# A change to a kernel

A Trainium2 kernel in raw Bass. Each change is traced through the code before it is run; then its result is given, and at the end why.

## The inputs

From the reference program:

~~~python
D_MODEL = 1024
BATCH = 1
SEQ = 512
DEPTH = 1
CTX_LEN = 256
GRID_W = 64
D_MIX = D_MODEL
RW_WIDTH = D_MIX // 2
RW_HEAD = 64
RW_HEADS = RW_WIDTH // RW_HEAD
DECAY_LORA = 64
AAA_LORA = 64
MLA_WIDTH = D_MIX - RW_WIDTH
MLA_HEADS = 8
QK_NOPE = 64
QK_ROPE = 32
QK_DIM = QK_NOPE + QK_ROPE
V_HEAD = MLA_WIDTH // MLA_HEADS
Q_LORA = 384
KV_LORA = 256
AXIS_DIM = QK_ROPE // 2
ROPE_THETA = 10000.0
Q_BLOCK = 128
NORM_EPS = 1e-6
LNX_EPS = 64e-5
ATTN_SCALE = QK_DIM ** -0.5
N_SHIFT = 3 * RW_WIDTH + 2 * DECAY_LORA + 2 * AAA_LORA
MLA_LAT = Q_LORA + KV_LORA + QK_ROPE
D_IN = N_SHIFT + RW_WIDTH + MLA_LAT + MLA_WIDTH
SPLITS = (N_SHIFT, N_SHIFT + RW_WIDTH, N_SHIFT + RW_WIDTH + MLA_LAT)
DEPTH_2 = 4
N_MIXERS = 3
HEAD_DIM = 64
MIX_WIDTH = D_MODEL
A_HEADS = 16
A_KV_HEADS = 4
A_GROUP = A_HEADS // A_KV_HEADS
A_IN = A_HEADS * HEAD_DIM + 2 * A_KV_HEADS * HEAD_DIM + MIX_WIDTH
B_HEADS = MIX_WIDTH // HEAD_DIM
WIN_H = 8
WIN_W = 16
C_HEADS = MIX_WIDTH // (2 * HEAD_DIM)
def setup_inputs(seed=0):
    out = dict(first_inputs(seed))
    for name, value in second_inputs(seed + 1).items():
        if name != "x":
            out[name + "_2"] = value
    return out
def setup_inputs(seed=0):
    import zlib
    import numpy as np
    out = dict(_drawn_inputs(seed))
    spreads = {}
    factors = {'ada_b': 3.98,
     'norm_g': 3.642,
     'rw_w2': 8.0,
     'rw_a0': 8.0,
     'rw_kk': 7.687,
     'rw_ka': 8.0,
     'rw_lnx_g': 8.0,
     'rw_lnx_b': 8.0,
     'mla_q_norm_g': 8.0,
     'mla_kv_norm_g': 8.0,
     'mla_w_uq': 4.961,
     'norm_g_2': 8.0,
     'ada_b_2': 7.901,
     'a_q_g_2': 8.0,
     'a_k_g_2': 8.0,
     'b_q_g_2': 8.0,
     'b_k_g_2': 8.0,
     'b_rpb_2': 8.0,
     'c_q_g_2': 8.0,
     'c_k_g_2': 8.0,
     'c_lam_q1_2': 64.0,
     'c_lam_k1_2': 64.0,
     'c_lam_q2_2': 7.788,
     'c_lam_k2_2': 22.007,
     'c_subln_g_2': 8.0}
    for name, (base, spread) in spreads.items():
        noise = np.random.default_rng([zlib.crc32(name.encode()), seed]).standard_normal(out[name].shape)
        drawn = base * np.exp(spread * noise) if base else spread * noise
        out[name] = jnp.asarray(drawn.astype(out[name].dtype))
    for name, factor in factors.items():
        out[name] = (out[name] * factor).astype(out[name].dtype)
    return out
~~~

## The kernel

This version passes the check below. Parts that the changes do not touch are left out, as marked.

~~~python
import math
from dataclasses import dataclass
from contextlib import ExitStack, contextmanager
import numpy as np
import concourse.bass as bass
from concourse import mybir
F32 = mybir.dt.float32
ALU = mybir.AluOpType
ACT = mybir.ActivationFunctionType
AX = mybir.AxisListType.X
P = 128
D = 1024
KT = D // P
SEQ, CTX = 512, 256
XT, CT = SEQ // P, CTX // P
NT = XT + CT
TOK = SEQ + CTX
GRID = 64
EPS = 1e-6
WCOLS = 512
RW = 512
HEAD = 64
PAIRS = RW // P
CH = 64
# ... lines 25 to 27 left out
SHIFT_TILES = N_SHIFT // P
Q_LORA, KV_LORA, QK_ROPE, QK_NOPE = 384, 256, 32, 64
QK = QK_NOPE + QK_ROPE
MH = 8
# ... lines 32 to 37 left out
PARAMS = [("c", 8), ("c_ctx", 8), ("c_2", 8), ("c_ctx_2", 8), ("ada_b", 24), ("norm_g", 8),
# ... lines 39 to 46 left out
MASKS = ["up", "low", "up_i", "low_i"] + [f"up{m}" for m in LEVELS] + [f"low{m}" for m in LEVELS] + ["eye"]
# ... lines 48 to 64 left out
    inv = (10000.0 ** (-np.arange(0, axis, 2, dtype=np.float32) / np.float32(axis))).astype(np.float32)
    tok = np.arange(SEQ)
    row, col = (tok // GRID).astype(np.float32), (tok % GRID).astype(np.float32)
# ... lines 68 to 74 left out
    both = np.stack([c, s]).reshape(2, NT, P, 4 * n)
    return np.ascontiguousarray(both.transpose(2, 0, 1, 3))
def shape_window():
    col, key = np.arange(P) % QCOLS, np.arange(KCOLS)[None]
# ... lines 79 to 84 left out
def wide(ap, axis, n):
    a = ap.unsqueeze(axis)
    shape = list(a.shape)
    shape[axis] = n
    return a.broadcast_to(shape)
QCOLS, KCOLS, SPAN = 16, 32, 48
# ... lines 91 to 96 left out
    def tick(self, n=1):
        self.count += n
        return self.sem, n
    def now(self):
        return self.sem, self.count
    def at(self, n):
        return self.sem, self.base + n
# ... lines 104 to 109 left out
        self.through = []
# ... lines 111 to 131 left out
        dst = self.slots[self.sent % self.SLOTS][:, 0:rows * width].rearrange("p (k n) -> p k n", k=rows)
        sync.dma_start(dst, src).then_inc(self.loaded[self.sent % self.SLOTS].sem, 16)
        self.sent += 1
    def get(self, eng, again=None):
        n = self.next if again is None else again
        if again is None:
            self.next += 1
        _, rows, width = self.chunks[n]
        eng.wait_ge(self.loaded[n % self.SLOTS].sem, 16 * (n // self.SLOTS + 1))
        return self.slots[n % self.SLOTS][:, 0:rows * width].rearrange("p (k n) -> p k n", k=rows)
# ... lines 142 to 148 left out
        self.psum = self.stack.enter_context(nc.psum_tensor("psum", [P, 8 * 512], F32))
# ... lines 150 to 152 left out
    def counter(self, name):
        if name not in self.counters:
            self.counters[name] = Counter(self.stack.enter_context(self.nc.semaphore(name)))
        return self.counters[name]
    def bank(self, i, n=1):
        return self.psum[:, 512 * i:512 * (i + n)]
# ... lines 159 to 163 left out
            def local(name, shape):
                return st.enter_context(self.nc.sbuf_tensor(f"{name}_{self.stages}", shape, F32))
# ... lines 166 to 233 left out
    last = {}
# ... lines 235 to 243 left out
        last[v] = done
# ... lines 245 to 251 left out
def mod_operands(pr, dve, silu_w, pick, block, step, chunks=1):
# ... lines 253 to 259 left out
    at = 2 * (chunks - 1 - c)
# ... lines 261 to 269 left out
        last = pe.matmul(ps[:, n * f:n * f + n], rows[:, P * f:P * f + P], pick[:, :], start=True, stop=True)
# ... lines 271 to 276 left out
def begin_stage(pr, out_t, bias_col, g_col):
    multiplied, copied, turned, operands = (pr.counter(s) for s in (
        "mod_multiplied", "mod_copied", "mod_turned", "mod_operands"))
    squared, rooted, scaled, flipped, moved_a, moved_v, chained, modulated = (pr.counter(n) for n in (
        "norm_squared", "norm_rooted", "norm_scaled", "norm_turned", "norm_moved_a", "norm_moved_v", "norm_chained",
        "norm_modulated"))
    with pr.stage() as (block, local):
# ... lines 284 to 288 left out
        def sums(c):
# ... lines 290 to 422 left out
def layer_in_stage(pr, layer, kind, ctx_out, q_t, k_t, v_s, z_s, follow=None):
# ... lines 424 to 431 left out
    units = []
# ... lines 433 to 440 left out
    pairs = [(units[2 * g][0], units[2 * g][3] // 2) for g in range(n // 2)]
# ... lines 442 to 457 left out
    with pr.stage() as (block, local):
# ... lines 459 to 462 left out
        at = 2 * WCOLS + (2 * NT * 64 if rope else 2 * 64)
        cos_g = work[:, 2 * WCOLS:at].rearrange("p (g t f) -> p g t f", g=2, f=64)
        sin_g = work[:, at:at + 2 * NT * 64].rearrange("p (g t f) -> p g t f", g=2, f=64) if rope else None
        sums = local("sums", [P, 2, 8])
# ... lines 467 to 521 left out
        parts = follow(local, entry) if follow else None
        taken = []
# ... lines 524 to 663 left out
        def _(pool):
# ... lines 665 to 689 left out
            def cross_of(i):
# ... lines 691 to 700 left out
                pool.tensor_tensor(cv, xv[:, :, :, ::-1, :], wide(sv, 1, h), ALU.mult).then_inc(*crossed.tick())
            def right_sums(c, piece):
# ... lines 703 to 708 left out
                if c >= 3 and piece == 0:
                    pool.wait_ge(*products.at(7 * (sum(in_chunk[:c - 1]) - plain)))
# ... lines 711 to 750 left out
        def _(dve):
# ... lines 752 to 765 left out
            def inverse_of(j):
# ... lines 767 to 770 left out
                dve.reciprocal(y, y).then_inc(*chained.tick())
# ... lines 772 to 780 left out
            def normalize(j):
# ... lines 782 to 788 left out
                dve.tensor_tensor(xv, ps(i)[:, 0:64 * h].rearrange("p (h f) -> p h f", h=h),
                                  wide(root[:, j % 2, 0:h], 2, 64), ALU.mult).then_inc(*normed.tick())
# ... lines 791 to 822 left out
            def sum_of(i):
# ... lines 824 to 826 left out
                dve.reduce_sum(sums[:, j % 2, 0:h],
                               square[:, j % 2, 0:64 * h].rearrange("p (h f) -> p h f", h=h), AX)\
                    .then_inc(*summed.tick())
# ... lines 830 to 873 left out
            for g in range(len(pairs) + 1):
# ... lines 875 to 897 left out
                if not parts or g < len(pairs):
# ... lines 899 to 901 left out
                if plain <= g < len(pairs):
# ... lines 903 to 906 left out
        def _(sync):
# ... lines 908 to 911 left out
            if parts:
                parts.sync(sync, "first")
                pr.weights.send(sync, taken[0] - 1)
                parts.sync(sync, "between")
            pr.weights.send(sync, taken[0])
            if parts:
                parts.sync(sync, "rest")
def bring_back(pr, sync):
    src = pr.x_aside.ap().rearrange("p (t n) -> p t n", t=NT)
    sync.dma_start(pr.X[:, :, :], src).then_inc(*pr.counter("x_back").tick(16))
# ... lines 922 to 929 stand in the diff
    (scored, maxed, exped, filled, taken_a, taken_v, summed, scaled, mixed, finished, operands) = (
        pr.counter(s) for s in (
            "at_scored", "at_maxed", "at_exped", "at_turned", "at_moved_a", "at_moved_v", "at_chained", "at_weighted",
# ... lines 933 to 950 stand in the diff
    for i in range(n):
        for g in range(parts(i)):
            filled_at[i, g] = len(filled_at) + 1
            on_v = g == 1
            taken_at[i, g] = (taken_v if on_v else taken_a), sum(1 for _, h in taken_at if (h == 1) == on_v) + 1
            if g == 2 or parts(i) == 1:
                in_turn.append((i, g))
    def taken(i, g):
        by, count = taken_at[i, g]
        return by.at(count)
    if spare is None:
        prob = local("prob", [P, 3, 2, TOK])
        prob_t = entry.free[:, 0:24 * P].rearrange("p (u x q) -> p u x q", u=2, x=12)
    else:
        flat = pr.h_t[:, :, :].rearrange("p k t -> p (k t)")
# ... lines 966 to 974 stand in the diff
    def place(i, m):
# ... lines 976 to 984 stand in the diff
        return slice(half * m, half * m + half)
# ... lines 986 to 992 stand in the diff
                    pe.wait_ge(*exped.at(min(2 * i + m - 2, 2 * n)))
            if 2 <= i and parts(i - 2) > 1:
                for g in range(2):
                    pe.wait_ge(*taken(i - 2, g))
            if i in gates_at:
                turn_gate(i)
            if i in rows_at:
                sum_rows(i)
            if i >= n:
                return
            if units[i]["rows"] == 64:
                for a in range(0, keys, 256):
                    for m in range(2):
                        last = pe.matmul(score(i, m, a, a + 256), units[i]["q"][m], units[i]["k"][m][:, a:a + 256],
                                         start=True, stop=True)
                        if a + 256 == keys:
                            last.then_inc(*scored.tick())
            else:
                for m in range(2):
                    for a in range(0, keys, 512):
                        b = min(a + 512, keys)
# ... lines 1014 to 1020 stand in the diff
                    entry.all_places(pe)
                if (i, g) in in_turn and in_turn.index((i, g)):
                    pe.wait_ge(*taken(*in_turn[in_turn.index((i, g)) - 1]))
                    if mod_cols_at >= 0 and i == mod_cols_at + 1:
                        pe.wait_ge(*columns_out.at(1))
                for x in range(4):
                    kt, m = 2 * g + x // 2, x % 2
# ... lines 1028 to 1034 stand in the diff
            for kt in range(kts(i)):
                if kt % 2 == 0:
                    pe.wait_ge(*taken(i, kt // 2))
                for m in range(2):
# ... lines 1039 to 1044 stand in the diff
            pe.wait_ge(*scaled.at(groups[group]["last"] + 1))
            for x, z in enumerate(zs):
                m, at = divmod(x, len(zs) // 2)
                last = pe.transpose(beside(i, m)[:, P * at:P * at + P], z, pr.eye[:, :])
            if i >= n:
                last.then_inc(*scored.tick())
        def sum_rows(i):
            w = pr.weights.get(pe)
            if rows_at[i] == 0:
                pe.wait_ge(*operands.at(2))
            for m in range(2):
                mod_row_sums(pe, beside(i, m), silu_w, w[:, :, 256 * m:256 * m + 256], rows_at[i], 6)
            pr.weights.release(scored.at(2 * i + 2))
        if part == "first":
            if entry:
                entry.scores(pe)
            do_score(0)
            return
        if entry:
            entry.second_place(pe)
# ... lines 1065 to 1070 stand in the diff
                pe.wait_ge(*maxed.at(2 * max(rows_at) + 2))
                pe.wait_ge(*taken(*[x for x in in_turn if x[0] <= i][-1]))
                mod_columns(pe, TURN[:, 0:48], mod_rows, pick).then_inc(*operands.tick())
            if i + 2 < n or i + 2 in gates_at:
                do_score(i + 2)
    def scalar(act, part):
        def take_gate(i, m):
            group = gates_at[i]
            cols = gate_part(group, m)
            if group:
                act.wait_ge(*finished.at(group))
            last = act.activation(gate_t[:, cols], beside(i, m)[:, 0:cols.stop - cols.start], ACT.Copy)
# ... lines 1083 to 1088 stand in the diff
                take_gate(i, m)
            if i >= 3:
# ... lines 1091 to 1096 stand in the diff
                act.wait_ge(*mixed.at(i - 1))
            act.activation(prob_t[:, i % 2, 4 * g:4 * g + 4, :], halves(turn_bank(i, g)), ACT.Copy)\
                .then_inc(*taken_a.tick())
        if part == "first":
            do_exp(0, 0)
            do_exp(0, 1)
# ... lines 1103 to 1111 stand in the diff
                do_exp(i + 1, 1)
            if i == mod_cols_at:
                act.wait_ge(*operands.at(3))
# ... lines 1115 to 1125 stand in the diff
            if i in rows_at:
                c, half = rows_at[i], slice(256 * m, 256 * m + 256)
                last = mod_take(dve, mod_rows[:, half], beside(i, m), c,
                                maxed.at(2 * row_steps[max(c - 1, 0)] + 2))
            last.then_inc(*maxed.tick())
        def do_inverse(i):
# ... lines 1132 to 1138 stand in the diff
                dve.wait_ge(*mixed.at(i - 1))
# ... lines 1140 to 1145 stand in the diff
                .then_inc(*finished.tick())
        if part == "first":
            do_max(0, 0)
            do_max(0, 1)
            return
        for i in range(n + 1):
            if i < n:
# ... lines 1153 to 1162 stand in the diff
                mod_operands(pr, dve, silu_w, pick, 1, operands, 6)
            if i >= 1 and units[i - 1]["last"]:
                finish(units[i - 1]["group"])
    def gpsimd(pool):
        if entry:
# ... lines 1168 to 1175 stand in the diff
        if spare is None:
            if entry:
                entry.residual_place(sp)
            bring_back(pr, sp)
        pr.weights.send(sp)
    return Parts(tensor, scalar, vector, gpsimd, sync)
def pair_attention_stage(pr, pairs, next_mod, spare):
    with pr.stage() as (block, local):
        parts = pair_attention(pr, local, pairs, next_mod, spare)
        @block.tensor
# ... lines 1186 to 1202 left out
def window_pairs(q_t, k_t, v_s, v_mixed, z_s):
    pairs = []
    for j in range(8):
        rows = [slice(64 * m, 64 * m + 64) for m in range(2)]
        head = [slice(64 * (2 * j + m), 64 * (2 * j + m + 1)) for m in range(2)]
        tiles = [dict(window=None, keys=CTX, q=[q_t[s, j, P * t:P * t + P] for s in rows],
# ... lines 1209 to 1211 left out
        pairs.append(dict(pair=j, tiles=tiles, dst=q_t[:, j, SEQ:TOK], shape=lambda x: x))
    for j in range(8):
        rows = [slice(64 * m, 64 * m + 64) for m in range(2)]
        head = [slice(64 * (2 * j + m), 64 * (2 * j + m + 1)) for m in range(2)]
        tiles = []
# ... lines 1217 to 1229 left out
        dst = q_t[:, j, 0:SEQ].rearrange("p (r t c) -> p t r c", t=XT, c=QCOLS)
        pairs.append(dict(pair=j, tiles=tiles, dst=dst,
                          shape=lambda x: x.rearrange("p (t r c) -> p t r c", t=XT, c=QCOLS)))
    return pairs
def window_attention(pr, local, entry, q_t, k_t, v_s, z_s):
    (scored, biased, maxed, exped, filled, emptied, summed, scaled, mixed, finished, operands) = (
        pr.counter(s) for s in (
            "at_scored", "at_weighted", "at_maxed", "at_exped", "at_turned", "at_moved_a", "at_chained", "at_combined",
            "at_mixed", "at_stored", "mod_operands"))
# ... lines 1239 to 1242 left out
    prob_t = scratch[:, 3 * D:5 * D].rearrange("p (u x q) -> p u x q", u=2, x=8)
    pairs = window_pairs(q_t, k_t, v_s, v_mixed, z_s)
    units, groups = [], []
    for pair in pairs:
        for col, tile in enumerate(pair["tiles"]):
            units.append(dict(group=len(groups), pair=pair["pair"], col=col, last=col == len(pair["tiles"]) - 1, **tile))
        groups.append(dict(dst=pair["dst"], shape=pair["shape"], last=len(units) - 1, z=[t["z"] for t in pair["tiles"]]))
    n = len(units)
    first_x = min(i for i, u in enumerate(units) if u["window"] is not None)
    SPARE, OUT = pr.bank(6), pr.bank(7)
# ... lines 1253 to 1257 left out
    def parts(i):
        return -(-2 * kts(i) // 4)
# ... lines 1260 to 1272 left out
    def before(at):
        return emptied.at(max((x for x in spare_users if x < at), default=0))
    final_unit = {table_of(i): i for i in range(first_x, n)}
    prob, prob2 = local("prob", [P, 3, 2 * CTX]), entry.free[:, 0:4 * CTX].rearrange("p (u k) -> p u k", u=2)
    gate_t = entry.late[0][:, 0:SEQ]
    raw = entry.late[1][:, 0:16 * SPAN].rearrange("p (m r c) -> p m r c", m=2, r=8)
    window = local("window", [P, 3 * KCOLS + 2])
    neg_max = local("neg_max", [P, 4, 2])
    total = local("total", [P, 4, 2])
    inv = local("inv_total", [P, 4, 2])
# ... lines 1283 to 1294 left out
    def tensor(pe, part):
        def do_score(i):
# ... lines 1297 to 1306 left out
            for a, size in enumerate(sizes):
                at = sum(sizes[:a])
                for m in range(2):
                    last = pe.matmul(score(i, m)[:, at:at + size], units[i]["q"][m], units[i]["k"][m][a],
                                     start=True, stop=True)
                    if a == len(sizes) - 1:
                        last.then_inc(*scored.tick())
        def do_turn(i):
            pe.wait_ge(*exped.at(2 * i + 2))
            for g in range(parts(i)):
                for x in range(4):
                    kt, m = 2 * g + x // 2, x % 2
                    last = pe.transpose(turned(i, g)[:, P * x:P * x + P], prob_of(i, m)[:, P * kt:P * kt + P],
                                        pr.eye[:, :])
                last.then_inc(*filled.tick())
        def do_mix(i):
            group, col = units[i]["group"], units[i]["col"]
            if i == first_x:
                pe.wait_ge(*blended.at(6))
            if col == 0 and group:
                pe.wait_ge(*finished.at(group))
            for kt in range(kts(i)):
                if kt % 2 == 0:
                    pe.wait_ge(*emptied.at(fills["probs", i, kt // 2]))
# ... lines 1331 to 1333 left out
            last.then_inc(*mixed.tick())
        def do_gate(group):
            at = fills["gate", group]
            pe.wait_ge(*scaled.at(groups[group]["last"] + 1))
            pe.wait_ge(*before(at))
            for x, z in enumerate(groups[group]["z"]):
                last = pe.transpose(SPARE[:, P * x:P * x + P], z, pr.eye[:, :])
            last.then_inc(*filled.tick())
# ... lines 1342 to 1348 left out
        for i in range(n + 1):
# ... lines 1350 to 1357 left out
            if i == mod_cols_at:
                pe.wait_ge(*maxed.at(2 * max(rows_at) + 2))
                pe.wait_ge(*before(fills["mod_cols"]))
                mod_columns(pe, SPARE[:, 0:48], mod_rows, pick).then_inc(*filled.tick())
            if i + 3 < n:
                do_score(i + 3)
    def scalar(act, part):
        def do_exp(i, m):
            act.wait_ge(*maxed.at(2 * i + m + 1))
            old = i - 2 if m else i - 3
            if old >= 0:
                act.wait_ge(*filled.at(fills["probs", old, parts(old) - 1]))
            act.activation(prob_of(i, m)[:, 0:units[i]["keys"]], score(i, m), ACT.Exp, bias=neg_max[:, i % 4, m:m + 1],
                           accum_out=total[:, i % 4, m:m + 1]).then_inc(*exped.tick())
        def take_turned(i, g):
            act.wait_ge(*filled.at(fills["probs", i, g]))
            if i >= 2:
                act.wait_ge(*mixed.at(i - 1))
            act.activation(prob_t[:, i % 2, 4 * g:4 * g + 4, :], turned(i, g).rearrange("p (x q) -> p x q", q=P),
                           ACT.Copy).then_inc(*emptied.tick())
        def take_gate(group):
            act.wait_ge(*filled.at(fills["gate", group]))
            if group:
                act.wait_ge(*finished.at(group))
            width = P * len(groups[group]["z"])
            act.activation(gate_t[:, 0:width], SPARE[:, 0:width], ACT.Copy).then_inc(*emptied.tick())
# ... lines 1384 to 1391 left out
        for i in range(n + 1):
# ... lines 1393 to 1397 left out
            if i == mod_cols_at:
                act.wait_ge(*filled.at(fills["mod_cols"]))
# ... lines 1400 to 1405 left out
    def vector(dve, part, beside_second=None):
        def do_max(i, m):
# ... lines 1408 to 1414 left out
            if i in rows_at:
                half = slice(256 * m, 256 * m + 256)
# ... lines 1417 to 1427 left out
            dve.tensor_tensor(groups[group]["dst"], shape(OUT[:, 0:width]), shape(gate_t[:, 0:width]), ALU.mult)\
                .then_inc(*finished.tick())
        def mix_values(x, at):
            cols, late = slice(at, at + WCOLS), window[:, 3 * KCOLS:3 * KCOLS + 2]
# ... lines 1432 to 1512 left out
def layer_out_stage(pr, m_t):
    projected, gated, added, spread, gates_copied, stored = (pr.counter(s) for s in (
        "out_projected", "out_gated", "out_added", "gate_spread", "gates_copied", "stored"))
    with pr.stage() as (block, local):
        delta = local("delta", [P, 2, WCOLS])
        gate = local("gate", [P, D])
        @block.tensor
        def _(pe):
            for f in range(KT):
                col = pr.modulation[:, 16 + f, 0:1]
# ... lines 1523 to 1542 left out
        def _(dve):
            dve.wait_ge(*gates_copied.at(1))
            for u in range(2 * XT):
                c, t = divmod(u, XT)
                cols = slice(WCOLS * c, WCOLS * c + WCOLS)
# ... lines 1548 to 1557 left out
        def _(sync):
            pr.weights.send(sync)
            for u in range(2 * XT):
                c, t = divmod(u, XT)
                cols = slice(WCOLS * c, WCOLS * c + WCOLS)
# ... lines 1563 to 1568 left out
def out_norm_stage(pr, tiles, m_t, bias_col, g_col, next_bank, columns=False, ctx_2=False):
    projected, gated, added = (pr.counter(s) for s in ("out_projected", "out_gated", "out_added"))
    spread, gates_copied = pr.counter("gate_spread"), pr.counter("gates_copied")
    (squared, rooted, scaled, flipped, normed_a, normed_v, chained, modulated) = (pr.counter(s) for s in (
        "norm_squared", "norm_rooted", "norm_scaled", "norm_turned", "norm_moved_a", "norm_moved_v", "norm_chained",
        "norm_modulated"))
# ... lines 1575 to 1582 left out
    with pr.stage() as (block, local):
        delta = local("delta", [P, 2, WCOLS])
        gate = local("gate", [P, 2, D])
        square = local("square", [P, D])
        ss, half, root = (local(x, [P, NT]) for x in ("sum_squares", "minus_half", "root"))
# ... lines 1588 to 1598 left out
        def _(pe):
# ... lines 1600 to 1610 left out
            for v in range(gates):
                for f in range(KT):
                    col = pr.modulation[:, 16 + f, v:v + 1]
# ... lines 1614 to 1683 left out
        def _(dve):
# ... lines 1685 to 1711 left out
            for c in range(2):
                for i, t in enumerate(tiles):
                    v = 0 if t < XT else 1
                    cols = slice(WCOLS * c, WCOLS * c + WCOLS)
# ... lines 1716 to 1736 left out
        def _(pool):
# ... lines 1738 to 1751 left out
            for c in range(2):
                for i, t in enumerate(tiles):
                    cols = slice(WCOLS * c, WCOLS * c + WCOLS)
# ... lines 1755 to 1821 left out
        at = 2 * NC * CH + NC * HEAD + XC * HEAD
# ... lines 1823 to 1855 left out
    tiles = SHIFT_TILES + RW // P
# ... lines 1857 to 1874 left out
        at = P * ((2 * q + row) % 4)
# ... lines 1876 to 2141 left out
        at = 5 * big + small * i
        b[name] = work[:, at:at + small].rearrange("p (d c t) -> p d c t", d=2, c=XC)
    at = 0
# ... lines 2145 to 2175 left out
    units = LATENTS[p]
# ... lines 2177 to 2180 left out
    finished = [x for x, u in enumerate(units)
                if u in (("z", 1), ("q", XT - 1), ("kv", NT - 1), ("z", XT - 1))]
# ... lines 2183 to 2186 left out
    mod_multiplied, mod_copied, mod_turned = (pr.counter(n) for n in ("mod_multiplied", "mod_copied", "mod_turned"))
# ... lines 2188 to 2195 left out
    def turn_bank(x):
        return pr.bank(3 if x % 2 else 2)
# ... lines 2198 to 2203 left out
        half = local("minus_half", [P, 2 * NT])
# ... lines 2205 to 2516 left out
def rwkv_core_stage(pr, p, masks, b):
# ... lines 2518 to 2537 left out
    eye = masks[:, MASKS.index("eye"), :]
# ... lines 2539 to 2543 left out
    def single(x, odd):
# ... lines 2545 to 2550 left out
    orders = [order_of(0), order_of(1)]
    def nth(n, d):
        return 2 * n + d + 1
    with pr.stage() as (block, local):
# ... lines 2555 to 2567 left out
        W, S, Y, U = 0, 2, 4, 6
        X, B = 6, 4
        @block.tensor
        def _(pe):
            for i, job in enumerate(jobs):
# ... lines 2573 to 2575 left out
                for n, c in enumerate(chunks):
                    cols = slice(col_of(c), col_of(c) + CH)
# ... lines 2578 to 2778 left out
        def _(pool):
            for d in range(2):
                t = b["inv_t"][:, d, :, :].rearrange("p c (s two) -> p c s two", two=2)[:, :, :, d]
                pool.tensor_copy(t, wide(single(eye, d), 1, NC)).then_inc(*identity.tick())
            for i in v_jobs:
                job = jobs[i]
                if job[0] == "nt":
# ... lines 2786 to 2788 left out
                    pool.tensor_tensor(b["levels"][0][:, job[1], a:e, :], out(job),
                                       wide(masks[:, MASKS.index(name), :], 1, e - a), ALU.mult).then_inc(*levelled.tick())
            for li, m, bi in steps:
# ... lines 2792 to 2800 left out
                pool.tensor_tensor(n_m[li % 2][:, d, a:e, :], b["m_ab_t"][:, d, a:e, :],
                                   wide(masks[:, MASKS.index(name), :], 1, e - a), ALU.mult).then_inc(*masked.tick())
def mla_branch(pr, mix_t, latent, last_pair, kept):
    with ExitStack() as st:
        def buf(name, shape):
            return st.enter_context(pr.nc.sbuf_tensor(name, shape, F32))
        q_t, k_t = buf("mla_q", [QK, MH, SEQ]), buf("mla_k", [QK, MH, TOK])
        v_s = buf("mla_v", [P, NT, RW])
        mla_heads_stage(pr, latent, q_t, k_t, v_s, mix_t, *last_pair)
        pairs = []
        for j in range(MH // 2):
            tiles = [dict(rows=QK, keys=TOK, q=[q_t[:, 2 * j + m, P * t:P * t + P] for m in range(2)],
# ... lines 2813 to 2817 left out
        pair_attention_stage(pr, pairs, next_mod=True, spare=kept)
def mla_heads_stage(pr, latent, q_t, k_t, v_s, mix_t, b, lnx, gate_s):
# ... lines 2820 to 2828 left out
    units = [("q", t) for t in range(XT)] + [("kv", t) for t in range(NT)]
    n = len(units)
    scale = QK ** -0.5
    with pr.stage() as (block, local):
# ... lines 2833 to 2858 left out
        def _(pe):
# ... lines 2860 to 2869 left out
            for i, (kind, t) in enumerate(units):
# ... lines 2871 to 2876 left out
                half = wn // 2
# ... lines 2878 to 2929 left out
        def _(dve):
# ... lines 2931 to 2957 left out
            for i, (kind, t) in enumerate(units):
# ... lines 2959 to 2964 left out
                if kind == "q":
# ... lines 2966 to 2968 left out
                    for s in range(2):
                        last = dve.tensor_tensor(cv[:, :, :, s, :], rv[:, :, :, 1 - s, :],
                                                 wide(sv[:, :, s, :], 1, MH), ALU.mult)
                    last.then_inc(*chained.tick())
                    dve.tensor_tensor(rp, raw[:, :, :], wide(rope[:, 0, t, :], 1, MH), ALU.mult)\
# ... lines 2974 to 2977 left out
                else:
                    dve.tensor_copy(rp, wide(kr[:, t, :], 1, MH)).then_inc(*built.tick())
# ... lines 2980 to 2994 left out
            sync.wait_ge(*x_again.at(16))
def grouped_pairs(pr, ctx_out, q_t, k_t, v_s, z_s):
    pairs = []
    for queries in [range(XT)] + ([range(XT, NT)] if ctx_out else []):
        keys = range(NT) if queries[0] < XT else range(XT, NT)
        kc = slice(P * keys[0], P * (keys[-1] + 1))
        for j in range(8):
            g = j // 2
            tiles = [dict(rows=64, keys=P * len(keys),
                          q=[q_t[64 * m:64 * m + 64, j, P * t:P * t + P] for m in range(2)],
# ... lines 3005 to 3011 stand in the diff
        tiles = list(range(NT))
        out_norm_stage(pr, tiles, m_t, PCOL["ada_b_2"] + 24 * (i + 1), PCOL["norm_g_2"] + 8 * (i + 1),
                       first_bank("ABCA"[i + 1], UNITS[i + 1]), columns="ABCA"[i + 1] == "B")
    for i, kind in enumerate("ABCA"):
        ctx_out = i < 3
        with ExitStack() as st:
            def buf(name, shape):
                return st.enter_context(pr.nc.sbuf_tensor(f"{name}_l{i}", shape, F32))
            z_s = buf("z", [P, NT, D])
            with ExitStack() as inner:
                def ibuf(name, shape):
                    return inner.enter_context(pr.nc.sbuf_tensor(f"{name}_l{i}", shape, F32))
                q_t = ibuf("q", [P, KT, TOK])
                k_t = ibuf("k", [P, 4 if kind == "A" else KT, TOK])
                v_s = ibuf("v", [P, NT, 256 if kind == "A" else D])
                if kind == "A":
                    heads = grouped_pairs(pr, ctx_out, q_t, k_t, v_s, z_s)
                    layer_in_stage(pr, i, kind, ctx_out, q_t, k_t, v_s, z_s, follow=lambda local, entry: pair_attention(
                        pr, local, heads, next_mod=ctx_out, entry=entry))
                elif kind == "B":
                    layer_in_stage(pr, i, kind, ctx_out, q_t, k_t, v_s, z_s, follow=lambda local, entry: window_attention(
                        pr, local, entry, q_t, k_t, v_s, z_s))
                else:
                    o_s = pr.h_t[:, :, :].rearrange("p k t -> p (k t)").rearrange("p (t n) -> p t n", t=NT)
                    layer_in_stage(pr, i, kind, ctx_out, q_t, k_t, v_s, z_s, follow=lambda local, entry: diff_attention(
                        pr, local, entry, i, diff_units(q_t, k_t, v_s), o_s, z_s, q_t))
                if kind == "A":
                    if ctx_out:
                        out_and_norm(i, q_t)
                    else:
                        layer_out_stage(pr, q_t)
                elif kind == "B":
                    out_and_norm(i, q_t)
                else:
                    out_and_norm(i, q_t)
def diff_units(q_t, k_t, v_s):
    units = []
    for queries in (range(XT, NT), range(XT)):
        keys = range(NT) if queries[0] < XT else range(XT, NT)
# ... lines 3051 to 3058 left out
def diff_attention(pr, local, entry, layer, units, o_s, z_s, m_t):
    (scored, maxed, exped, filled, emptied, inverted, ratioed, combined, mixed, stored, operands) = (
        pr.counter(s) for s in (
            "at_scored", "at_maxed", "at_exped", "at_turned", "at_moved_a", "at_chained", "at_weighted", "at_combined",
            "at_mixed", "at_stored", "mod_operands"))
    squared, summed, rooted, gained, normed, pool_chained, gain_loaded = (pr.counter(s) for s in (
# ... lines 3065 to 3068 left out
    TURN, OUT = pr.bank(6), pr.bank(7)
# ... lines 3070 to 3076 left out
    def parts(i):
        return -(-kts(i) // 4)
# ... lines 3079 to 3090 left out
    prob = entry.free[:, 0:3 * TOK].rearrange("p (u k) -> p u k", u=3)
    prob_t = entry.rows[:, 0:2 * TOK].rearrange("p (u x q) -> p u x q", u=2, x=NT)
    neg_max = local("neg_max", [P, 4, 2])
    total = local("total", [P, 4, 2])
    inv = local("inv_total", [P, 4, 2])
# ... lines 3096 to 3100 left out
    sums = local("head_sums", [P, 2, 8])
    keep = local("in_range", [P, 2, 8])
    half = local("minus_half", [P, 8])
# ... lines 3104 to 3120 left out
    def tensor(pe, part):
        def do_score(i):
            keys = units[i]["keys"]
            for m in range(2 if i >= 2 else 0):
                pe.wait_ge(*exped.at(2 * i + m - 2))
            for a in range(0, keys, 256):
                for m in range(2):
                    last = pe.matmul(score(i, m, a, a + 256), units[i]["q"][m], units[i]["k"][m][:, a:a + 256],
                                     start=True, stop=True)
                    if a + 256 == keys:
                        last.then_inc(*scored.tick())
        def do_turn(i, g):
# ... lines 3133 to 3140 left out
            last.then_inc(*filled.tick())
        def do_mix(i):
            if i:
                pe.wait_ge(*stored.at(i))
            for kt in range(kts(i)):
                if kt % 4 == 0:
                    pe.wait_ge(*emptied.at(fills["probs", i, kt // 4]))
                last = pe.matmul(out_ps(i), prob_t[:, i % 2, kt, :], units[i]["v"][kt],
                                 start=(kt == 0), stop=(kt == kts(i) - 1))
            last.then_inc(*mixed.tick())
# ... lines 3151 to 3156 left out
        for i in range(n + 1):
# ... lines 3158 to 3170 left out
            if i in mod_rows_at:
# ... lines 3172 to 3175 left out
                mod_row_sums(pe, TURN, silu_w, w, mod_rows_at[i], 6).then_inc(*filled.tick())
                pr.weights.release(filled.at(at))
            if i == mod_cols_at:
                pe.wait_ge(*emptied.at(fills["mod_cols"] - 1))
                mod_columns(pe, TURN[:, 0:48], mod_rows, pick).then_inc(*filled.tick())
# ... lines 3181 to 3189 left out
    def scalar(act, part):
        def do_exp(i, m):
            keys = units[i]["keys"]
            act.wait_ge(*maxed.at(2 * i + m + 1))
            if m == 0 and i >= 3:
                act.wait_ge(*filled.at(fills["probs", i - 3, parts(i - 3) - 1]))
# ... lines 3196 to 3200 left out
            act.activation(dst, score(i, m, 0, keys), ACT.Exp, bias=neg_max[:, i % 4, m:m + 1],
                           accum_out=total[:, i % 4, m:m + 1]).then_inc(*exped.tick())
        def take_turned(i, g):
            act.wait_ge(*filled.at(fills["probs", i, g]))
            if i >= 2:
                act.wait_ge(*mixed.at(i - 1))
            a, b = 4 * g, min(4 * g + 4, kts(i))
            act.activation(prob_t[:, i % 2, a:b, :], TURN[:, 0:P * (b - a)].rearrange("p (x q) -> p x q", q=P),
                           ACT.Copy).then_inc(*emptied.tick())
        def take_out(i):
            act.wait_ge(*mixed.at(i + 1))
            act.activation(o_s[:, units[i]["tile"], P * units[i]["head"]:P * units[i]["head"] + P], out_ps(i),
                           ACT.Copy, scale=inv[:, i % 4, 0:1]).then_inc(*stored.tick())
# ... lines 3214 to 3251 left out
    def vector(dve, part, beside_second=None):
        def do_max(i, m):
            keys = units[i]["keys"]
# ... lines 3255 to 3262 left out
        def combine(i):
            keys = units[i]["keys"]
# ... lines 3265 to 3379 left out
    pr = Program(nc, args, out)
    a = args
    pr.X = pr.keep("x_tiles", [P, NT, D])
    pr.h_t = pr.keep("h_t", [P, KT, TOK])
    pr.par = pr.keep("params", [P, NPARAM])
    pr.eye = pr.keep("eye", [P, P])
    pr.silu_c = pr.keep("silu_c", [P, 32])
    pr.mu_self = pr.keep("mu_self", [P, SHIFT_TILES])
    pr.half_w0a0 = pr.keep("half_w0a0", [P, 16])
    pr.one_ka = pr.keep("one_ka", [P, 4])
    pr.ones = pr.keep("ones_column", [P, 2])
    pr.mod_sums = pr.keep("mod_sums", [P, 24, 2])
    pr.modulation = pr.keep("modulation", [P, 24, 2])
    pr.norm_scale = pr.keep("norm_scale", [P, 8, 2])
    pr.lam = pr.keep("lam", [P, 8])
    pr.rpb_pad = nc.dram_tensor("rpb_pad", [16 * 15 * P], F32)
    pr.x_aside = nc.dram_tensor("x_aside", [P, NT * D], F32)
    pr.rpb_wide = nc.dram_tensor("rpb_wide", [16 * 15 * QCOLS * SPAN], F32)
    pr.weights = Weights(pr)
# ... lines 3399 to 3412 left out
def host_params(inputs):
# ... lines 3414 to 3419 left out
    cols = [np.asarray(sources[n]).reshape(-1, P).T for n, _ in PARAMS]
    return np.ascontiguousarray(np.concatenate(cols, axis=1))
# ... lines 3422 to 3443 left out
~~~

## The check

Each version is built for the chip and then run in the instruction-level simulator with its race detector on. The run must end, and the outputs must be finite and agree with the reference within bounds. A version can fail by a data race, a semaphore race, a deadlock, NaN or inf, wrong values, a read of memory that it has not written, or a refusal by the build. The simulator fills memory that was never written with NaN and refuses most reads of bytes that still belong to an earlier tile.

## Change 1, to the kernel above

~~~diff
--- before.py
+++ after.py
@@ -922,8 +922,11 @@
 def pair_units(pairs):
     units, groups = [], []
     for pair in pairs:
-        for u, tile in enumerate(pair["tiles"]):
-            units.append(dict(group=len(groups), col=u, last=u == len(pair["tiles"]) - 1, **tile))
+        if pair.get("joined"):
+            units.append(dict(group=len(groups), col=0, last=True, joined=True, tiles=pair["tiles"]))
+        else:
+            for u, tile in enumerate(pair["tiles"]):
+                units.append(dict(group=len(groups), col=u, last=u == len(pair["tiles"]) - 1, joined=False, **tile))
         groups.append(dict(dst=pair["dst"], last=len(units) - 1, z=[t["z"] for t in pair["tiles"]]))
     return units, groups
 def pair_attention(pr, local, pairs, next_mod, spare=None, entry=None):
@@ -933,18 +936,22 @@
             "at_mixed", "at_stored", "mod_operands"))
     units, groups = pair_units(pairs)
     n = len(units)
+    single = sum(not u["joined"] for u in units)
     TURN, OUT = pr.bank(6), pr.bank(7)
-    gate_out, columns_out = pr.counter("sub_gated"), pr.counter("mod_copied")
+    gate_out, columns_out, gate_turned = pr.counter("sub_gated"), pr.counter("mod_copied"), pr.counter("at_gate_turned")
     mod_rows_at = {}
     for c in range(6 if next_mod else 0):
-        at = (c + 1) * n // 7
+        at = (c + 1) * single // 7
         mod_rows_at[at - 1 if units[at]["last"] else at] = c
-    gates_at = {i + 2: u["group"] for i, u in enumerate(units) if u["last"]}
+    late_gates = {i + 1: u["group"] for i, u in enumerate(units) if u["last"] and single < n and i >= single - 1}
+    gates_at = {i + 2: u["group"] for i, u in enumerate(units) if u["last"] and i + 1 not in late_gates}
     rows_at = {i + 2: c for i, c in mod_rows_at.items()}
     row_steps = sorted(rows_at)
     mod_cols_at = max(mod_rows_at, default=-4) + 1
+    def joined(i):
+        return i < n and units[i]["joined"]
     def kts(i):
-        return units[i]["keys"] // P
+        return 4 if joined(i) else units[i]["keys"] // P
     def parts(i):
         return kts(i) // 2
     filled_at, taken_at, in_turn = {}, {}, []
@@ -966,9 +973,9 @@
         prob = flat[:, 0:6 * TOK].rearrange("p (u m k) -> p u m k", u=3, m=2)
         prob_t = spare[:, 0:24 * P].rearrange("p (u x q) -> p u x q", u=2, x=12)
     gate_t = local("gate_t", [P, SEQ])
-    neg_max = local("neg_max", [P, 4, 2])
-    total = local("total", [P, 4, 2])
-    inv = local("inv_total", [P, 4, 2])
+    neg_max = local("neg_max", [P, 4, 4])
+    total = local("total", [P, 4, 4])
+    inv = local("inv_total", [P, 4, 4])
     if next_mod:
         mod_rows = local("mod_rows", [P, WCOLS])
         silu_w, pick = local("silu_wide", [P, KT, 42]), local("pick_rows", [P, 12])
@@ -976,9 +983,15 @@
         return 2 * ((2 * i + m) % 3)
     def score(i, m, a=0, b=TOK):
         return pr.bank(place(i, m), 2)[:, a:b]
+    def joined_bank(i, m):
+        return pr.bank(2 * ((2 * single - 3 + i - single) % 3) + m)
+    def late_half(i):
+        return slice(0, SEQ) if i == single - 1 else slice(CTX * ((i - single) % 2), CTX * ((i - single) % 2) + CTX)
     def beside(i, m):
         return pr.bank(place(i, m), 2)[:, TOK:TOK + 256]
     def turn_bank(i, g):
+        if joined(i):
+            return joined_bank(i, g)
         return TURN if g == 2 or parts(i) == 1 else pr.bank(place(i, 1) + g)
     def gate_part(group, m):
         half = P * len(groups[group]["z"]) // 2
@@ -986,7 +999,23 @@
     def halves(x):
         return x.rearrange("p (x q) -> p x q", q=P)
     def tensor(pe, part):
+        def joined_score(i):
+            if i == single + 1:
+                pe.wait_ge(*exped.at(2 * single - 1))
+            else:
+                before = single - 2 if i == single else single - 1 if i == single + 2 else i - 3
+                for g in range(2):
+                    pe.wait_ge(*taken(before, g))
+            for t, tile in enumerate(units[i]["tiles"]):
+                for m in range(2):
+                    last = pe.matmul(joined_bank(i, m)[:, CTX * t:CTX * t + CTX], tile["q"][m], tile["k"][m],
+                                     start=True, stop=True)
+                    if t:
+                        last.then_inc(*scored.tick())
         def do_score(i):
+            if joined(i):
+                joined_score(i)
+                return
             keys = units[i]["keys"] if i < n else 0
             for m in range(2):
                 if 2 * i + m >= 3:
@@ -1014,7 +1043,18 @@
                         last = pe.matmul(score(i, m, a, b), units[i]["q"][m], units[i]["k"][m][:, a:b],
                                          start=True, stop=True)
                     last.then_inc(*scored.tick())
+        def joined_turn(i):
+            for m in range(2):
+                pe.wait_ge(*exped.at(2 * i + m + 1))
+                for x in range(4):
+                    kt, t = divmod(x, 2)
+                    at = CTX * t + P * kt
+                    last = pe.transpose(turn_bank(i, m)[:, P * x:P * x + P], prob[:, i % 3, m, at:at + P], pr.eye[:, :])
+                last.then_inc(*filled.tick())
         def do_turn(i):
+            if joined(i):
+                joined_turn(i)
+                return
             pe.wait_ge(*exped.at(2 * i + 2))
             for g in range(parts(i)):
                 if entry and i == 0 and turn_bank(i, g) is TURN:
@@ -1028,7 +1068,21 @@
                     last = pe.transpose(turn_bank(i, g)[:, P * x:P * x + P],
                                         prob[:, i % 3, m, P * kt:P * kt + P], pr.eye[:, :])
                 last.then_inc(*filled.tick())
+        def joined_mix(i):
+            group = units[i]["group"]
+            pe.wait_ge(*finished.at(group if i == single else group - 1))
+            for m in range(2):
+                pe.wait_ge(*taken(i, m))
+            for kt in range(2):
+                for m in range(2):
+                    weights = prob_t[:, i % 2, 4 * m + 2 * kt:4 * m + 2 * kt + 2, :].rearrange("p x q -> p (x q)")
+                    last = pe.matmul(OUT[64 * m:64 * m + 64, late_half(i)], units[i]["tiles"][0]["v"][m][kt], weights,
+                                     start=(kt == 0), stop=(kt == 1))
+            last.then_inc(*mixed.tick())
         def do_mix(i):
+            if joined(i):
+                joined_mix(i)
+                return
             group, col = units[i]["group"], units[i]["col"]
             if col == 0 and group:
                 pe.wait_ge(*finished.at(group))
@@ -1039,6 +1093,17 @@
                     last = pe.matmul(OUT[64 * m:64 * m + 64, P * col:P * col + P], units[i]["v"][m][kt],
                                      prob_t[:, i % 2, 2 * kt + m, :], start=(kt == 0), stop=(kt == kts(i) - 1))
             last.then_inc(*mixed.tick())
+        def late_gate(i):
+            group = late_gates[i]
+            pe.wait_ge(*scaled.at(i))
+            if i == single:
+                pe.wait_ge(*taken(*in_turn[-1]))
+            else:
+                pe.wait_ge(*finished.at(group if i == single + 1 else group - 1))
+            for x, z in enumerate(groups[group]["z"]):
+                at = late_half(i - 1).start + P * x
+                last = pe.transpose(TURN[:, at:at + P], z, pr.eye[:, :])
+            last.then_inc(*gate_turned.tick())
         def turn_gate(i):
             group = gates_at[i]
             zs = groups[group]["z"]
@@ -1065,6 +1130,8 @@
         for i in range(-1, n + 1):
             if 0 <= i < n:
                 do_turn(i)
+            if i in late_gates:
+                late_gate(i)
             if i >= 1:
                 do_mix(i - 1)
             if i == mod_cols_at:
@@ -1083,6 +1150,9 @@
             if m:
                 last.then_inc(*gate_out.tick())
         def do_exp(i, m):
+            if joined(i):
+                joined_exp(i, m)
+                return
             keys = units[i]["keys"]
             act.wait_ge(*maxed.at(2 * i + m + 1))
             if i in gates_at:
@@ -1091,6 +1161,20 @@
                 act.wait_ge(*filled.at(filled_at[i - 3, parts(i - 3) - 1]))
             act.activation(prob[:, i % 3, m, 0:keys], score(i, m, 0, keys), ACT.Exp, bias=neg_max[:, i % 4, m:m + 1],
                            accum_out=total[:, i % 4, m:m + 1]).then_inc(*exped.tick())
+        def late_gate(i):
+            group = late_gates[i]
+            act.wait_ge(*gate_turned.at(i - single + 1))
+            act.wait_ge(*finished.at(group if i <= single + 1 else group - 1))
+            half = late_half(i - 1)
+            act.activation(gate_t[:, half], TURN[:, half], ACT.Copy).then_inc(*gate_out.tick())
+        def joined_exp(i, m):
+            act.wait_ge(*maxed.at(2 * i + m + 1))
+            act.wait_ge(*filled.at(filled_at[i - 3, parts(i - 3) - 1]))
+            for t in range(2):
+                cols, x = slice(CTX * t, CTX * t + CTX), 2 * m + t
+                last = act.activation(prob[:, i % 3, m, cols], joined_bank(i, m)[:, cols], ACT.Exp,
+                                      bias=neg_max[:, i % 4, x:x + 1], accum_out=total[:, i % 4, x:x + 1])
+            last.then_inc(*exped.tick())
         def take_turned(i, g):
             act.wait_ge(*filled.at(filled_at[i, g]))
             if i >= 2:
@@ -1103,9 +1187,13 @@
         if part != "rest":
             return
         for i in range(n):
-            take_turned(i, 0)
+            if not joined(i):
+                take_turned(i, 0)
             if i + 1 < n:
                 do_exp(i + 1, 0)
+            if joined(i):
+                take_turned(i, 0)
+                late_gate(i)
             if parts(i) > 2:
                 take_turned(i, 2)
             if i + 1 < n:
@@ -1115,11 +1203,20 @@
                 act.activation(pr.mod_sums[:, :, :].rearrange("p (c f) v -> p c f v", c=6),
                                TURN[:, 0:48].rearrange("p (f c v) -> p c f v", c=6, v=2), ACT.Copy)\
                     .then_inc(*columns_out.tick())
-        act.wait_ge(*scored.at(2 * n + 1))
-        for m in range(2):
-            take_gate(n + 1, m)
+        if late_gates:
+            late_gate(n)
+        else:
+            act.wait_ge(*scored.at(2 * n + 1))
+            for m in range(2):
+                take_gate(n + 1, m)
     def vector(dve, part, beside_second=None):
         def do_max(i, m):
+            if joined(i):
+                dve.wait_ge(*scored.at(2 * i + m + 1))
+                dve.tensor_reduce(neg_max[:, i % 4, 2 * m:2 * m + 2],
+                                  joined_bank(i, m).rearrange("p (t k) -> p t k", t=2), AX, ALU.max, negate=True)\
+                    .then_inc(*maxed.tick())
+                return
             keys = units[i]["keys"]
             dve.wait_ge(*scored.at(2 * i + m + 1))
             last = dve.tensor_reduce(neg_max[:, i % 4, m:m + 1], score(i, m, 0, keys), AX, ALU.max, negate=True)
@@ -1132,7 +1229,8 @@
             dve.wait_ge(*exped.at(2 * i + 2))
             if i >= 4:
                 dve.wait_ge(*scaled.at(i - 3))
-            dve.reciprocal(inv[:, i % 4, :], total[:, i % 4, :]).then_inc(*summed.tick())
+            sums = slice(0, 4 if joined(i) else 2)
+            dve.reciprocal(inv[:, i % 4, sums], total[:, i % 4, sums]).then_inc(*summed.tick())
         def take_turned(i, g):
             dve.wait_ge(*filled.at(filled_at[i, g]))
             if i >= 2:
@@ -1140,6 +1238,11 @@
             dve.tensor_copy(prob_t[:, i % 2, 4 * g:4 * g + 4, :], halves(turn_bank(i, g))).then_inc(*taken_v.tick())
         def finish(group):
             dve.wait_ge(*mixed.at(groups[group]["last"] + 1))
+            if groups[group]["last"] + 1 in late_gates:
+                half = late_half(groups[group]["last"])
+                dve.wait_ge(*gate_out.at(group + 1))
+                dve.tensor_tensor(groups[group]["dst"], OUT[:, half], gate_t[:, half], ALU.mult).then_inc(*finished.tick())
+                return
             dve.wait_ge(*gate_out.at(group + 1))
             width = P * len(groups[group]["z"])
             dve.tensor_tensor(groups[group]["dst"], OUT[:, 0:width], gate_t[:, 0:width], ALU.mult)\
@@ -1153,10 +1256,12 @@
                 do_inverse(i)
             if i + 1 < n:
                 do_max(i + 1, 0)
-            if i < n and parts(i) > 1:
+            if i < n and parts(i) > 1 and not joined(i):
                 take_turned(i, 1)
             if i + 1 < n:
                 do_max(i + 1, 1)
+            if joined(i):
+                take_turned(i, 1)
             if i == 0 and beside_second:
                 beside_second()
             if i == 0 and next_mod:
@@ -1168,8 +1273,15 @@
             entry.gates(pool)
         for i in range(n):
             pool.wait_ge(*summed.at(i + 1))
+            if joined(i):
+                for t, tile in enumerate(units[i]["tiles"]):
+                    z = tile["z"].rearrange("p (m f) -> p m f", m=2)
+                    inverse = inv[:, i % 4, :].rearrange("p (m t) -> p m t", t=2)[:, :, t]
+                    last = pool.tensor_tensor(z, z, wide(inverse, 2, 64), ALU.mult)
+                last.then_inc(*scaled.tick())
+                continue
             z = units[i]["z"].rearrange("p (m f) -> p m f", m=2)
-            pool.tensor_tensor(z, z, wide(inv[:, i % 4, :], 2, 64), ALU.mult).then_inc(*scaled.tick())
+            pool.tensor_tensor(z, z, wide(inv[:, i % 4, 0:2], 2, 64), ALU.mult).then_inc(*scaled.tick())
     def sync(sp, part):
         if part != "rest":
             return
@@ -3005,7 +3117,7 @@
                           k=[k_t[64 * m:64 * m + 64, g, kc] for m in range(2)],
                           v=[[v_s[:, k, 64 * g:64 * g + 64] for k in keys] for m in range(2)],
                           z=z_s[:, t, P * j:P * j + P]) for t in queries]
-            pairs.append(dict(tiles=tiles, dst=q_t[:, j, P * queries[0]:P * (queries[-1] + 1)]))
+            pairs.append(dict(tiles=tiles, dst=q_t[:, j, P * queries[0]:P * (queries[-1] + 1)], joined=queries[0] >= XT))
     return pairs
 def second_block(pr):
     def out_and_norm(i, m_t):
~~~

### Trace

1. The hunks, in the diff's order.
- `pair_units`: a joined pair becomes one unit with `tiles`, `col=0`, `last=True`.
- Header: `single`, new semaphore `at_gate_turned`, `mod_rows_at` spread over `single`, `late_gates`, narrower `gates_at`, `joined`, `kts`.
- `neg_max`, `total`, `inv`: last axis 2 to 4.
- `joined_bank`, `late_half`, `turn_bank`: banks 0 to 5, halves of TURN (6) and OUT (7).
- PE: `joined_score`, `joined_turn`, `joined_mix`, `late_gate`.
- ACT: `joined_exp`, `late_gate`, changed loop order, new tail.
- DVE: joined `do_max`, `do_inverse` width, `finish` by half, later `take_turned`.
- Pool: two z products per joined unit.
- `grouped_pairs`: `joined=queries[0] >= XT`.

2. Unit counts. With `ctx_out`, 8 pairs of 4 tiles give `single=32`, and 8 joined pairs give n=40. Without context pairs, n=single=32. The MLA pairs carry no `joined` key and `get` yields None, so n=single=16 and `late_gates` is empty. Both of those keep the old path.

3. Side work. `(c+1)*32//7` gives 4, 9, 13, 18, 22, 27. Unit 27 is last, so 27 becomes 26. `rows_at` is 6, 11, 15, 20, 24, 28 and `gates_at` is 5, 9, ..., 29 (groups 0 to 6), so the `beside` columns never clash. `mod_cols_at`=27 waits `maxed.at(58)`, which DVE gives in its trip 27 from scores issued in PE trip 26. `late_gates` is 32 to group 7, 33 to group 8, ..., 40 to group 15. No `do_score` past n remains, so `scored` stays at two per unit.

4. Score banks. `joined_bank` is `2*((29+i)%3)+m`: unit 32 gets banks 2,3; 33 gets 4,5; 34 gets 0,1; 35 gets 2,3.
Unit 30 was turned in place(30,1)=2, and unit 32 waits `taken(30,g)`. Unit 31's m=0 score was in 4,5, and unit 33 waits `exped.at(63)`, exactly exp(31,0). Unit 31 was turned in 0,1, and unit 34 waits `taken(31,g)`. Unit 35 waits `taken(32,g)`. Each bank is freed by the wait that names its last reader.

5. Do row tiles collide? The scores run t0m0, t0m1, t1m0, t1m1, with m=0 on rows 0 to 63 into bank b and m=1 on rows 64 to 127 into bank b+1. The Trainium skill's PSUM page forbids different row tiles in one bank at once; here each bank sees one row tile. The second `start=True` clears bits, not data, so the t=0 columns survive. The `scored` increments sit on t=1 for each m, and the tensor page has matmuls complete in program order.

6. Layout. Max writes `neg_max[2m:2m+2]` over (t,k), and exp reads bias `2*m+t`. Prob columns are 256t+128kt; the turn places x=2kt+t at 4m+x. The mix takes `4m+2kt` for two entries, 256 queries, as the moving operand. `tiles[0]["v"]` serves both tiles, since keys and g are equal. Output is 64 by 256 at partitions 64m. Between kt=0 and kt=1 of an m, only the other m writes OUT, in other quadrants, so no `has_written` bit is lost.

7. Inverses. Single units write and invert only 0:2; joined units write all four `total` entries before `reciprocal` on 0:4. No unwritten byte is read. Pool selects (m t) at t, giving [P,2] widened over 64, for each tile's z. Each core runs its share of both products in order, and completion needs all cores, so the last increment covers both. Slot reuse is held by `scaled.at(i-3)`.

8. Fills and takes. Joined units have parts=2: two fills, (i,0) taken by ACT, (i,1) by DVE, no entry in `in_turn`. ACT's order stays ascending in i. `prob_t` slot i%2 waits `mixed.at(i-1)`, which is mix(i-2). `prob` slot i%3 waits `filled_at[i-3, parts-1]`.

9. Cycle test, trips 32 and 33.
PE 32: turn(32) needs exped 65, 66 from ACT trip 31. Late gate 32 needs `scaled.at(32)` and take (31,2); then mix(31), then score(34).
DVE 32: inverse, max(33), take(32,1), then finish(7) with mixed 32 and gate_out 8.
ACT 32: exp(33,0), take(32,0), late gate with gate_turned 1 and finished 7, exp(33,1).
PE 33: turn(33) needs exped 68; late gate 33 needs finished 8, from the end of DVE trip 32; then mix(32).
All sources are earlier work. Last trip: PE 40 waits scaled 40 and finished 14, turns group 15, mixes 39; the ACT tail waits gate_turned 9 and finished 14. `gate_out` reaches 7+9=16, which finish(15) wants. No cycle.

10. Halves of gate_t and TURN. Gate 33 (half 0) and gate 34 (half 1) both wait finished 8, which follows group 7's full-width use. Gate 35 waits finished 9, after group 8 used half 0. Could ACT read TURN half 0 for gate 33 while PE writes half 1 for gate 34? ACT runs `late_gate(33)` before exp(34,1), and `joined_turn(34)` waits `exped.at(70)` first. ScalarE's queue is strict FIFO, so that pair is ordered.

11. Halves of OUT. Mix(32) waits finished 8. Mix(33) also waits `finished.at(group-1)`=8, yet writes OUT half 1, while finish(8) reads OUT half 0 on DVE. Same bank 7, same quadrants. Does anything else order them? `taken(33,1)` and maxed 70 precede finish(8) in DVE trip 33, and nothing PE waits on before mix(33) follows it. The bytes are disjoint: mix(34) into half 0 waits finished 9. By bytes there is no race; by bank the pair is unordered, and the PSUM page says overlapping accesses collide.

12. Can they overlap in time? After mixed 33, PE still runs four fp32 scores of unit 35, eight transposes and two gate transposes before mix(33). After gate_out 9, ACT runs two exps of about 400 ns each, which turn(34) needs. After max(34,1), DVE has a 512-column copy and a 256-column product, about 1.05 µs. PE's path from the same point holds those exps, then four transposes, then the gate, and is longer. So finish(8) should end before mix(33) starts on ordinary timing, though no semaphore says so.

13. Space. Three tensors grow by 32 bytes per partition each, 96 in all, and one semaphore is added. The total cannot be formed here, and the growth is small.

14. Weighing. Values, counts, slots and cycles close. The one weak place is the OUT bank in step 11: halves safe by bytes through `finished.at(group-1)`, separated by time but not by semaphore on the bank. A detector that demands order per bank would report it as a race; one that goes by bytes or real overlap would not. The riskiest new access is `joined_mix` into the other half of OUT, and the line that protects its own bytes is `pe.wait_ge(*finished.at(group if i == single else group - 1))`. The forecast is a pass, with the bank conflict as the main alternative.

Verdict before the run: it passes the check (chance of passing: 62 in 100).

### Result

The version failed with a data race.

~~~text
PsumBankConflict: PSUM bank conflict (core 0): PE WRITE(psum) and the earlier DVE READ(psum) both use PSUM bank 7, partitions 0-31, and nothing orders them: the earlier instruction is DVE instruction #1416 and engine PE is only synchronized with DVE instructions through #1415.
Prior Instruction I-15748 : DVE TensorTensor wait:S[sub_gated]>=13 out=[dt.float32@q_l0_set+512:[[6144, 128], [1, 256]]] in=[dt.float32@psum_set+3584:[[4096, 128], [1, 256]], dt.float32@gate_t_14_set:[[512, 128], [1, 256]]] op=AluOpType.mult  update:S[at_stored]++1
Current Instruction I-13697 :  PE Matmult wait:S[at_moved_v]>=50 out=[dt.float32@psum_set+3840:[[4096, 64], [1, 256]]] in=[dt.float32@early_work_14_set+1536:[[4608, 128], [1, 256]], dt.float32@v_l0_set+1024:[[1536, 128], [1, 64]]] start_tensor_calc=True stop_tensor_calc=False tile_size=(128, 64) tile_position=(0, 0) 
~~~

## Trying a fix

Step 11 found it: DVE #1416 is `finish(8)`, reading OUT's first half (bank 7, +3584); the PE Matmult at +3840 is mix(33). `finished.at(group - 1)` omits that read. `late_gate` slips likewise at trip 40, missed by step 10: ACT may still read TURN's other half.

~~~diff
--- before.py
+++ after.py
@@ -1071,5 +1071,5 @@
         def joined_mix(i):
             group = units[i]["group"]
-            pe.wait_ge(*finished.at(group if i == single else group - 1))
+            pe.wait_ge(*finished.at(group))
             for m in range(2):
                 pe.wait_ge(*taken(i, m))
@@ -1100,5 +1100,5 @@
                 pe.wait_ge(*taken(*in_turn[-1]))
             else:
-                pe.wait_ge(*finished.at(group if i == single + 1 else group - 1))
+                pe.wait_ge(*finished.at(group))
             for x, z in enumerate(groups[group]["z"]):
                 at = late_half(i - 1).start + P * x
~~~

Mix(33) now waits for finish(8). Gate 40 waits `finished.at(15)`, hence finish(14), which follows ACT's `gate_out` 15. The risk is a cycle: finish(8) needs mix(32), gate 33 and `taken` work from PE trip 33, all before trip 34's new waits; trip 40 likewise needs only mix(38) and gate 39. Counts and space are unchanged. A bank conflict in left-out code remains possible, but a pass is likely. Chance of passing: 88 in 100.

The patched version passed the check.

The run confirms that no reported conflict remains, though the patched version was not run on a chip. The fault is cured. The patch gives up the overlap of one unit's product with the next unit's gate transposes and mix. In trips 34 to 39 its second hunk asks for more order than bank 6 needs, since each turn's `exped` wait already puts the gate transposes after ACT's read there. Trip 40's hunk was not tested alone. "needs only mix(38) and gate 39" is false: `finish(14)` also queues behind `take_turned(39, 1)`, hence turn(39), still in trip 39.

## Why change 1 failed

The Trainium skill's PSUM page gives the rule: guard by bank × quadrant, not by address. Before the change, `do_mix` kept it with `if col == 0 and group:` and `pe.wait_ge(*finished.at(group))`, so a new group waited for the last product out of the whole of `OUT`. On a chip, overlap raises `PSUM_COLLISION` and corrupts the read. Whether the two accesses overlap there was not run.

The trace in hindsight. Step 11 reached the fault: "by bank the pair is unordered". Step 12 then dismissed it with "finish(8) should end before mix(33) starts on ordinary timing", and step 14 forecast a pass. It was assumed that the detector might judge bytes or real overlap. A duration is no guard: two exps of about 400 ns and a few transposes were set against 1.05 µs of DVE work.

What to look for was the last DVE instruction that PE is known to have passed. mix(33) waits `taken(33, 1)`, and finish(8) is the very next DVE instruction after that take, as the loop shows: `if joined(i):`, `take_turned(i, 1)` and then `finish(units[i - 1]["group"])`.

Steps 4 and 8 hold on recount. Step 10's pair, gates 33 and 34, is really ordered, through `exped.at(70)`. That order comes from the turn, and n is 40, so PE trip 40 runs no turn. In the failing version `late_gate(40)` waits `scaled.at(40)` and `finished.at(14)`, and neither follows ACT's `late_gate(39)`. By the code this is a second unordered pair of the same kind, in bank 6; no run showed it. So step 14's "The one weak place is the OUT bank" is false. A step that clears one trip should be repeated for the last one.

To carry over. When a change lets two engines use one PSUM bank, split into halves or not, demand a semaphore path between their accesses on each bank × quadrant, whether they read or write. Disjoint columns and estimated durations do not order them.
